# A change to a kernel

A Trainium2 kernel in Tile. Each change is traced through the code before it is run; then its result is given, and at the end why.

## The inputs

From the reference program:

~~~python
D_MODEL = 2048
BATCH = 1
SEQ = 128
DEPTH = 1
DEC_BATCH = 1
DEC_SEQ = 256
PAST_LEN = 128
GRID_W = 64
CHUNK = 128
EPS = 1e-6
M_HEADS = 4
M_DK = 256
M_DV = 256
M_WIDTH = M_HEADS * M_DV
R_HEADS = 8
R_DK = 128
R_DV = 128
R_WIDTH = R_HEADS * R_DV
ROPE_BASE = 10000.0
ROPE_FREQS = R_DK // 4
S_HEADS = 16
S_P = 64
S_GROUPS = 2
S_N = 128
S_WIDTH = S_HEADS * S_P
CONV_W = 4
CONV_CH = S_WIDTH + 2 * S_GROUPS * S_N
D_FF = 4 * D_MODEL
N_BRANCH = 3
IN_SIZES = (M_HEADS * M_DK, M_HEADS * M_DK, M_WIDTH, M_WIDTH, 2 * M_HEADS, 2 * M_HEADS,
            R_HEADS * R_DK, R_HEADS * R_DK, R_WIDTH, R_WIDTH,
            S_WIDTH, CONV_CH, 2 * S_HEADS,
            N_BRANCH * D_MODEL)
IN_COLS = sum(IN_SIZES)
kernel_name = "hybrid_mlstm_retnet_ssd_diffusion_step"
_first_inputs = setup_inputs
_narrow_inputs = setup_inputs
~~~

The reference program's inputs, by name, type and shape:

~~~text
x_prompt: float32 [1, 128, 2048]
x_sample: float32 [1, 256, 2048]
c: float32 [1, 2048]
state_mlstm_C: float32 [1, 1, 2, 4, 256, 256]
state_mlstm_n: float32 [1, 1, 2, 4, 256]
state_mlstm_m: float32 [1, 1, 2, 4]
state_ret: float32 [1, 1, 2, 8, 128, 128]
state_ssd: float32 [1, 1, 2, 16, 64, 128]
c_ctx: float32 [2048]
w_mod: float32 [1, 2048, 12288]
b_mod: float32 [1, 12288]
norm_mix_g: float32 [1, 2048]
norm_mlp_g: float32 [1, 2048]
w_in: float32 [1, 2048, 16944]
m_igate_b: float32 [1, 2, 4]
m_fgate_b: float32 [1, 2, 4]
m_norm_g: float32 [1, 1024]
r_decay: float32 [1, 2, 8]
r_norm_g: float32 [1, 1024]
s_conv_w: float32 [1, 4, 1536]
s_conv_b: float32 [1, 1536]
s_dt_bias: float32 [1, 2, 16]
s_a_log: float32 [1, 2, 16]
s_d: float32 [1, 16]
s_norm_g: float32 [1, 1024]
w_br_m: float32 [1, 1024, 2048]
w_br_r: float32 [1, 1024, 2048]
w_br_s: float32 [1, 1024, 2048]
w_out: float32 [1, 2048, 2048]
w_ff1: float32 [1, 2048, 8192]
w_ff2: float32 [1, 8192, 2048]
final_norm_g: float32 [2048]
~~~

## The kernel

This version passes the check below. Parts that the changes do not touch are left out, as marked.

~~~python
from collections import deque
from contextlib import ExitStack
import concourse.bass as bass
import concourse.tile as tile
from concourse import mybir
from concourse._compat import with_exitstack
F32 = mybir.dt.float32
F32R = mybir.dt.float32r
AF = mybir.ActivationFunctionType
ALU = mybir.AluOpType
PSUM = bass.MemoryType.PSUM
DRAM = bass.MemoryType.DRAM
D = 2048
T = 384
KT = D // 128
DFF = 8192
EPS = 1e-6
MQ, MK, MV, MO, MI = 0, 1024, 2048, 3072, 4096
RQ, RK, RV, RG = 4112, 5136, 6160, 7184
SZ, SX, SDT, GL = 8208, 9232, 10768, 10800
GRP = ((0, 0, 128), (1, 128, 384))
CW = {}
CWID = 0
for _n, _s in (("ident", 128), ("wkp", 2), ("sel2", 2), ("mm", 1), ("dm", 1), ("dmm", 1), ("sgn", 1), ("eps", 2),
               ("triU", 128), ("triL", 128), ("relF", 128), ("relB", 128), ("bigF", 128), ("bigB", 128),
               ("pqF", 128), ("pqB", 128), ("cosq", 128), ("sinq", 128), ("cosk", 128), ("sink", 128), ("ones", 128)):
    CW[_n] = (CWID, _s)
    CWID += _s
CW0 = CW["triU"][0]
class Block:
# ... lines 31 to 36 stand in the diff
                norm_mlp_g, w_in, m_igate_b, m_fgate_b, m_norm_g, r_decay, r_norm_g, s_conv_w, s_conv_b,
                s_dt_bias, s_a_log, s_d, s_norm_g, w_br_m, w_br_r, w_br_s, w_out, w_ff1, w_ff2,
                final_norm_g, y_prompt, y_sample, new_C, new_n, new_m, new_ret, new_ssd):
    nc = tc.nc
    act, dve, pool, pe, sp = nc.scalar, nc.vector, nc.gpsimd, nc.tensor, nc.sync
    RAWB, SPB = 6, 3
    class Pool:
        def __init__(self, name, side="left", space=None):
            self.st = ExitStack()
            kw = {"space": space} if space is not None else {"side": side, "reuse_waits": "tile"}
            self.p = self.st.enter_context(tc.tile_pool(name=name, bufs=1, **kw))
        def __call__(self, shape, name, bufs=1, tag=None, dt=F32):
            return self.p.tile(shape, dt, name=name, tag=tag or name, bufs=bufs)
        def close(self):
            self.st.close()
    psum = Pool("psum", space=PSUM)
    dram = Pool("dram", space=DRAM)
    cst = Pool("cst")
    strm = Pool("strm")
# ... lines 56 to 62 stand in the diff
        return strm([128, 1024], "raw", bufs=RAWB)
    def r3(ap, a):
        return ap.rearrange("p (a b) -> p a b", a=a)
    def rnd(out, in_, **kw):
        act.activation(out=out, in_=in_, func=AF.Copy, **kw)
    def tt(eng, out, a, b, op):
        eng.tensor_tensor(out=out, in0=a, in1=b, op=op)
    def bcast(ap, axis, n):
        u = ap.unsqueeze(axis)
        s = list(u.shape)
        s[axis] = n
        return u.to_broadcast(s)
    def mm(out, l, r, start=True, stop=True):
        pe.matmul(out, l, r, start=start, stop=stop)
    def tp(out, in_):
        n = in_.shape[0]
        pe.transpose(out, in_, ident[0:n, 0:n])
    raw_list, unit_list = [], []
    raws, splits, done = {}, {}, set()
    pos = {"raw": 0, "split": 0, "used": 0}
# ... lines 83 to 92 stand in the diff
            unit_list.append((blk, len(raw_list) - 1, k0, uk))
            tune["due"] += tune["rate"]
            if mods and tune["due"] >= 1:
                m = mods.popleft()
                tune["due"] -= 3 if m[2] == 7 else 1
                raw_list.append((mod_src(*m), 2))
                unit_list.append((Block("M", m, None, KT), len(raw_list) - 1, 0, 1))
    def raw_done(i):
        done.add(i)
        while pos["used"] in done:
            done.discard(pos["used"])
            pos["used"] += 1
    def emit_raws():
        while pos["raw"] < min(len(raw_list), pos["used"] + RAWB):
            src, nk = raw_list[pos["raw"]]
            t = raw_tile()
            sp.dma_start(out=r3(t, nk), in_=src)
            raws[pos["raw"]] = t
            pos["raw"] += 1
    def emit_splits(n):
        while pos["split"] < min(n, len(unit_list)):
            i = pos["split"]
            blk, ri, k0, uk = unit_list[i]
# ... lines 116 to 119 left out
            if blk.kind != "M":
                s = raws.pop(ri)
                hi = strm([128, 1024], "whi", bufs=SPB, dt=F32R)
                lo = strm([128, 1024], "wlo", bufs=SPB, dt=F32R)
                rnd(hi, s)
                tt(dve, lo, s, hi.bitcast(F32), ALU.subtract)
                splits[i] = (r3(hi, uk), r3(lo, uk))
                raw_done(ri)
            pos["split"] += 1
    def flush_evac():
        for b in pend_evac:
            b.evac(b.ps)
            b.ps = None
            if b.post:
                b.post()
        pend_evac.clear()
    def later(n, fn):
        delayed.append([n, fn])
    def run_delayed(everything=False):
        cur = delayed[:]
        delayed.clear()
        for e in cur:
            e[0] -= 1
            if e[0] <= 0 or everything:
                e[1]()
            else:
                delayed.append(e)
    def bg_steps(n):
        while n and bg:
            try:
                next(bg[0])
                n -= 1
            except StopIteration:
                bg.popleft()
# ... lines 154 to 202 stand in the diff
    def K(n):
        o, s = CW[n]
        return cp[:, o:o + s]
    ident, ones = K("ident"), K("ones")
    start = Pool("start", "right")
    xt = start([128, 3, D], "xt")
    xsrc = [x_prompt[0], x_sample[0, 0:128], x_sample[0, 128:256]]
    crow = start([32, 128], "crow")
    vr1 = start([64, 128], "vr1")
    def rows(v):
        return v.rearrange("(a b) -> a b", b=128)
    sp.dma_start(out=crow[0:16], in_=rows(c_ctx))
    sp.dma_start(out=crow[16:32], in_=rows(c[0]))
    sp.dma_start(out=cp[:, 0:CW0], in_=cpack[:, 0:CW0])
    for i in range(3):
        sp.dma_start(out=xt[:, i], in_=xsrc[i])
    for o, v in ((0, norm_mix_g[0]), (16, norm_mlp_g[0]), (32, b_mod[0, 0:D]), (48, b_mod[0, D:2 * D])):
        sp.dma_start(out=vr1[o:o + 16], in_=rows(v))
# ... lines 221 to 231 left out
    def load_later(dst, src):
        later_loads.append(lambda: sp.dma_start(out=dst, in_=src))
    cs = cst([128, KT, 32], "cs")
    pool.memset(cs, 0.0)
    zero = cs[0:1].bitcast(mybir.dt.bfloat16)[:, :, 32:64]
    zcol = cs[0:1].bitcast(mybir.dt.bfloat16).rearrange("p k (m e) -> p (k m) e", e=8)[:, :, 4]
    pt = bank()
    tp(pt[:, 0:32], crow)
    for v in range(2):
        act.activation(out=cs[:, :, v], in_=pt[:, 16 * v:16 * v + 16], func=AF.Silu)
    pt = bank()
    tp(pt[:, 0:64], vr1)
# ... lines 244 to 246 left out
    dve.tensor_scalar(out=b_sc, in0=b_sc, scalar1=1.0, scalar2=None, op0=ALU.add)
# ... lines 248 to 251 left out
    def take_vectors(vr2, vr3):
        p = bank()
        tp(p[:, 0:84], vr2)
        tp(p[:, 84:100], vr3)
        dve.tensor_copy(out=vec[:, 64:164], in_=p[:, 0:100])
    scr_mod = dram([2, 2, D], "scr_mod")
    macc = cst([128, 2, 512], "macc")
    dq = deque()
    def mod_src(m, q, r):
        o = m * D + 512 * q
        return w_mod[0, 256 * r:256 * r + 256, o:o + 512].rearrange("(k p) f -> p k f", p=128)
    def mod_init(m, q):
        o = m * D + 512 * q
        for v in range(2):
            sp.dma_start(out=macc[0:1, v], in_=b_mod[0:1, o:o + 512])
# ... lines 267 to 270 left out
    def mod_tile(m, q, r, t, ri):
        t = r3(t, 2)
        def op(kk, v):
            dve.scalar_tensor_tensor(out=macc[:, v], in0=t[:, kk], scalar=cs[:, 2 * r + kk, v:v + 1], in1=macc[:, v],
                                     op0=ALU.mult, op1=ALU.add)
        def last():
            op(1, 1)
            raw_done(ri)
        dq.extend((lambda: op(0, 0), lambda: op(0, 1), lambda: op(1, 0), last))
        if r == 7:
            dq.extend((None, lambda: mod_end(m, q)))
    def mod_end(m, q):
        p = bank()
        if m in (3, 4):
            for j in range(4):
                for v in range(2):
                    mm(p[:, 2 * j + v:2 * j + v + 1], macc[:, v, 128 * j:128 * j + 128], ones[:, 0:1])
            kk = slice(4 * q, 4 * q + 4)
            pv = r3(p[:, 0:8], 4)
            if m == 3:
                dve.tensor_copy(out=shF[:, kk], in_=pv)
            else:
                dve.scalar_tensor_tensor(out=scF[:, kk], in0=pv, scalar=1.0, in1=bcast(gmlp[:, kk], 2, 2),
                                         op0=ALU.add, op1=ALU.mult)
        else:
            for v in range(2):
                mm(p[32 * v:32 * v + 32], ones[:, 0:32], macc[:, v])
            row = macc[0:64, 0]
            act.copy(out=row, in_=p[0:64])
            for v in range(2):
                later(1, lambda v=v: sp.dma_start(out=scr_mod[0 if m == 2 else 1, v:v + 1, 512 * q:512 * q + 512],
# ... lines 302 to 316 left out
    for i in range(3):
        act.activation(out=junk[:, D * i:D * i + D], in_=xt[:, i], func=AF.Square, accum_out=ss[:, i:i + 1])
    act.activation(out=rst, in_=ss, func=AF.Sqrt, scale=1.0 / D, bias=K("eps")[:, 0:1])
    dve.reciprocal(out=rst, in_=rst)
    scA, shA, scF, shF = (cst([128, KT, 2], n) for n in ("scA", "shA", "scF", "shF"))
# ... lines 322 to 328 left out
    for g, (k0, n) in enumerate(groups):
        seq = [("m", (g, m, hf), w_mod[0, 1024 * hf:1024 * hf + D // n, m * D + 128 * k0:m * D + 128 * k0 + 128 * n], KT // n)
               for m in (1, 0) for hf in range(n)]
        ws = [("w", (g, u), w_in[0, 128 * k0:128 * k0 + 128 * n, GL + D + 1024 // n * u:GL + D + 1024 // n * u + 1024 // n], n)
              for u in range(2 * n)]
        todo.extend(seq + ws if n == 1 else seq[0:2] + ws[0:2] + seq[2:4] + ws[2:4])
    def st_pump():
        while todo and held[todo[0][0]] < (4 if todo[0][0] == "m" else RAWB):
            kind, key, src, nk = todo.popleft()
            held[kind] += 1
            t = start([128, 2048], "mraw", bufs=4) if kind == "m" else raw_tile()
            sp.dma_start(out=r3(t, nk), in_=src.rearrange("(k p) f -> p k f", p=128))
            (mraw if kind == "m" else wraw)[key] = r3(t, nk)
    def st_scale(g):
        k0, n = groups[g]
        xi = xt[:, :, 128 * k0:128 * k0 + 128 * n]
        tt(pool, xi, xi, bcast(rst, 2, 128 * n), ALU.mult)
    def st_gemv(g, m):
# ... lines 347 to 349 left out
        if m == 1:
            mps[g] = bank("gemv")
        o = 0 if m else 128 * n
        for hf in range(n):
            t = mraw.pop((g, m, hf))
            nk = KT // n
            for kk in range(nk):
                k = nk * hf + kk
                q = k % 4
                mm(mps[g][32 * q:32 * q + 32, o:o + 128 * n], cs[:, k], t[:, kk], k < 4, k >= 12)
            held["m"] -= 1
        if m == 0:
            p = mps.pop(g)
            mps[g] = macc[:, g % 2, 0:256 * n]
            act.copy(out=mps[g], in_=p[:, 0:256 * n])
# ... lines 365 to 367 left out
    def st_vec(g):
        if g >= NG:
            return
        k0, n = groups[g]
        r = mps.pop(g)
        p = bank()
        for j in range(2 * n):
            mm(p[:, 2 * j:2 * j + 2], r[:, 128 * j:128 * j + 128], K("sel2"))
        kk = slice(k0, k0 + n)
        tt(dve, scA[:, kk], r3(p[:, 0:2 * n], n), bcast(b_sc[:, kk], 2, 2), ALU.add)
        tt(dve, scA[:, kk], scA[:, kk], bcast(gmix[:, kk], 2, 2), ALU.mult)
        tt(dve, shA[:, kk], r3(p[:, 2 * n:4 * n], n), bcast(b_sh[:, kk], 2, 2), ALU.add)
    def st_build(g):
        if g >= NG:
            return
        k0, n = groups[g]
        for k in range(k0, k0 + n):
            p = bank()
            for c_ in range(3):
                tp(p[:, 128 * c_:128 * c_ + 128], xt[:, c_, 128 * k:128 * k + 128])
            t = start([128, T], "ht", bufs=2)
            for v, a, b in GRP:
                if k % 2:
                    act.activation(out=t[:, a:b], in_=p[:, a:b], func=AF.Identity, scale=scA[:, k, v:v + 1],
                                   bias=shA[:, k, v:v + 1])
                else:
                    dve.tensor_scalar(out=t[:, a:b], in0=p[:, a:b], scalar1=scA[:, k, v:v + 1],
                                      scalar2=shA[:, k, v:v + 1], op0=ALU.mult, op1=ALU.add)
            rnd(hhi[:, k], t)
            tt(dve, hlo[:, k], t, hhi[:, k].bitcast(F32), ALU.subtract)
    def st_split(i):
# ... lines 399 to 403 left out
        s_ = wraw.pop((g, u))
        hi = strm([128, n, w], "whi", bufs=SPB, dt=F32R)
        lo = strm([128, n, w], "wlo", bufs=SPB, dt=F32R)
        rnd(hi, s_)
        tt(dve, lo, s_, hi.bitcast(F32), ALU.subtract)
        wsp[i] = (hi, lo)
        held["w"] -= 1
        st_pump()
    def st_half(i, half):
        g, u = units[i]
        k0, n = groups[g]
        if half:
            st_split(i + 2)
        wh, wl = wsp[i]
        nc_ = 8 // n
        for c_ in range(nc_ // 2 * half, nc_ // 2 * half + nc_ // 2):
            p = gbank()[:, 0:T]
            q = slice(128 * c_, 128 * c_ + 128)
            for kk in range(n):
                k = k0 + kk
                mm(p, wh[:, kk, q], hhi[:, k], kk == 0, False)
                mm(p, wh[:, kk, q], hlo[:, k], False, False)
                mm(p, wl[:, kk, q], hhi[:, k], False, kk == n - 1)
            a = acc[:, nc_ * u + c_]
            if g == 0:
                act.copy(out=a, in_=p)
            elif n == 1 and c_ % 2:
                t = start([128, T], "at", bufs=2)
                act.copy(out=t, in_=p)
                tt(pool, a, a, t, ALU.add)
            else:
                tt(dve, a, a, p, ALU.add)
# ... lines 436 to 438 left out
    def g_prep(hf):
# ... lines 440 to 444 left out
        for lo_, n, w, o in ((0, 4, 4, 0), (16, 2, 16, 16)):
# ... lines 446 to 448 left out
            rnd(dh, src)
            tt(dve, dl, src, dh.bitcast(F32), ALU.subtract)
        gates_w.append((gh, gl_))
# ... lines 452 to 465 left out
    for g, (k0, n) in enumerate(groups):
# ... lines 467 to 496 left out
    gps = gbank()
    for k in range(KT):
        gh, gl_ = gates_w[k // 8]
        mm(gps[:, 0:T], gh[:, k % 8], hhi[:, k], k == 0, False)
        mm(gps[:, 0:T], gh[:, k % 8], hlo[:, k], False, False)
        mm(gps[:, 0:T], gl_[:, k % 8], hhi[:, k], False, k == KT - 1)
    for r_ in range(2):
        t = raws[r_] = raw_tile()
        sp.dma_start(out=r3(t, 4), in_=w_in[0, 512 * r_:512 * r_ + 512, MQ:MQ + 256].rearrange("(k p) f -> p k f", p=128))
    pos["raw"] = 2
    for j in range(4):
        sp.dma_start(out=scr_g[KT + 4 * j:KT + 4 * j + 4].rearrange("k p t -> p k t"), in_=acc[:, 4 * j:4 * j + 4])
    start.close()
    gt = Pool("gt", "right")
    ypm = Pool("ypm", "right")
    Pm = P["m"] = Pool("pm", "right")
# ... lines 513 to 517 left out
    def gates():
        z = Pm([128, T], "z", bufs=2, tag="W")
        act.activation(out=z, in_=gps[:, 0:T], func=AF.Identity, bias=biasv)
# ... lines 521 to 525 left out
        dve.tensor_scalar(out=zp, in0=z, scalar1=K("sgn"), scalar2=0.0, op0=ALU.mult, op1=ALU.max)
        act.activation(out=u, in_=az, func=AF.Exp, scale=-1.0)
        act.activation(out=alog, in_=alog, func=AF.Exp)
        yield
        dve.tensor_scalar(out=p, in0=u, scalar1=2.0, scalar2=None, op0=ALU.add)
        dve.reciprocal(out=p, in_=p)
# ... lines 532 to 534 left out
        yield
        for n in (15, 13, 11, 9, 7, 5, 3):
            dve.scalar_tensor_tensor(out=p, in0=p, scalar=1.0 / n, in1=s2, op0=ALU.add, op1=ALU.mult)
            if n == 9:
                yield
        dve.scalar_tensor_tensor(out=p, in0=p, scalar=1.0, in1=s, op0=ALU.add, op1=ALU.mult)
# ... lines 541 to 543 left out
        act.copy(out=sh, in_=spl[64:128])
# ... lines 545 to 555 left out
        for c_ in range(3):
# ... lines 557 to 561 left out
        for c_ in range(3):
# ... lines 563 to 565 left out
        act.copy(out=CS, in_=cp_[0:64, 0:T])
# ... lines 567 to 570 left out
        for c_ in range(3):
# ... lines 572 to 607 left out
        sp.dma_start(out=scr[0], in_=TT)
        sp.dma_start(out=scr[1], in_=E)
        sp.dma_start(out=scr[2], in_=CS)
        sp.dma_start(out=scr3, in_=e3[:, 0:3])
# ... lines 612 to 638 left out
        sp.dma_start(out=asc, in_=scr3.partition_broadcast(128))
# ... lines 640 to 680 left out
        for c_ in range(3):
# ... lines 682 to 685 left out
        act.copy(out=ktok[:, 2], in_=b1[:, 0:256])
        yield
        sT = bank()
        for c_ in range(3):
# ... lines 690 to 735 left out
        for c_ in range(3):
# ... lines 737 to 762 left out
        dve.reciprocal(out=sq[:, 0:3], in_=sq[:, 0:3])
# ... lines 764 to 780 left out
    mods.extend((m, q, r) for m, q in quarters for r in range(8))
    mod_begin()
    tune.update(rate=0.6, pops=3)
# ... lines 784 to 790 left out
        p_ = bank()
# ... lines 792 to 804 left out
    for h in range(4):
        strip(W, MO + 256 * h, KT, h_op, m_evac_o(h), pre=drain if h == 3 else None, post=m_end if h == 3 else None)
# ... lines 807 to 810 left out
    def s_conv(j):
        def f(ps):
            Ps = P["s"]
            acs = []
            for i in range(2):
# ... lines 816 to 822 left out
                act.activation(out=ac, in_=xp[:, 0:387], func=AF.Identity, scale=convw[:, 0, ct:ct + 1],
                               bias=convb[:, ct:ct + 1])
# ... lines 825 to 841 left out
    def s_scan(g):
# ... lines 843 to 879 left out
        def outs(c_):
# ... lines 881 to 888 left out
            if c_:
                for d in range(2):
# ... lines 891 to 894 left out
                    tt(pool, yo, yo, t, ALU.add)
        h0 = Ps([128, 2, 4, 128], "h0", tag="ys_")
        hT = Ps([128, 2, 2, 512], "hT")
        for d in range(2):
            for j in range(4):
                hh = 8 * g + 2 * j
                sp.dma_start(out=h0[:, d, j], in_=state_ssd[0, 0, d, hh:hh + 2].rearrange("h p n -> (h p) n"))
# ... lines 902 to 905 left out
        for c_ in range(3):
            q = slice(128 * c_, 128 * c_ + 128)
            p_ = bank()
            for j in range(4):
                tp(p_[:, 128 * j:128 * j + 128], xc[g][:, j, q])
            act.copy(out=xtok[:, c_], in_=p_)
        yield
        p_ = bank()
        cb = bank()
        for c_ in range(3):
            q = slice(128 * c_, 128 * c_ + 128)
            tp(p_[:, q], BT[:, q])
            mm(cb[:, q], BT[:, q], CT[:, q])
        dve.tensor_copy(out=btok, in_=r3(p_[:, 0:T], 3))
        cbm = Ps([128, 2, T], "cbm")
        for d, tri in ((0, "triU"), (1, "triL")):
            tt(dve, r3(cbm[:, d], 3), r3(cb[:, 0:T], 3), bcast(K(tri), 1, 3), ALU.mult)
        yield
        for d in range(2):
            p_ = bank()
            for j in range(4):
                tp(p_[:, 128 * j:128 * j + 128], h0[:, d, j])
            act.copy(out=hT[:, d, 0], in_=p_)
        xws = []
        for a in range(2):
            for d in range(2):
                xw = Ps([128, 512], "xw", bufs=4, tag="t2")
                tt(pool, r3(xw, 8), r3(xtok[:, a * (1 + d)], 8), bcast(wdt[:, a * (1 + d), hd[d]], 2, 64), ALU.mult)
                xws.append(xw)
        yield
        for d in range(2):
            p_ = bank()
            for j in range(4):
                mm(p_[:, 128 * j:128 * j + 128], xws[d][:, 128 * j:128 * j + 128], btok[:, 0])
            so = Ps([128, 4, 128], "so", bufs=4, tag="t2")
            act.copy(out=so, in_=r3(p_, 4))
            for j in range(4):
                hh = 8 * g + 2 * j
                later(1, lambda d=d, j=j, hh=hh, so=so: sp.dma_start(
                    out=new_ssd[0, 0, d, hh:hh + 2].rearrange("h p n -> (h p) n"), in_=so[:, j]))
        pipe(0)
        yield
        for d in range(2):
            p_ = bank()
            mm(p_, btok[:, 1 + d], xws[2 + d])
            tt(pool, r3(hT[:, d, 1], 8), r3(hT[:, d, 0], 8), bcast(asc[:, hd[d], 1 + d], 2, 64), ALU.mult)
            tt(dve, hT[:, d, 1], hT[:, d, 1], p_, ALU.add)
        pipe(1)
        yield
        ys = Ps([128, 3, 512], "ys_")
        for n in range(2, 8):
            pipe(n)
            yield
        for j in range(4):
            p_ = bank()
            i = 4 * g + j
            for c_ in range(3):
                tp(p_[:, 128 * c_:128 * c_ + 128], ys[:, c_, 128 * j:128 * j + 128])
            act.copy(out=y_s[:, i], in_=p_[:, 0:T])
            if j % 2:
                yield
    def s_evac_z(j):
        def f(ps):
# ... lines 969 to 972 left out
            for i in range(2):
# ... lines 974 to 978 left out
                act.activation(out=sqs if ct == 0 else s2, in_=y_s[:, ct], func=AF.Square)
                if ct:
                    tt(pool, sqs, sqs, s2, ALU.add)
                pool.tensor_scalar(out=y_s[:, ct], in0=y_s[:, ct], scalar1=gs[:, ct:ct + 1], scalar2=None, op0=ALU.mult)
        return f
    def s_end():
        p_ = bank()
        mm(p_[:, 0:T], ones, SS["sqs"])
        run_delayed(True)
        P["s"].close()
        P["hl"] = Pool("hl", "right")
        Rs = P["Rs"] = P["hl"]([128, T], "Rs")
        act.activation(out=Rs, in_=p_[:, 0:T], func=AF.Sqrt, scale=1.0 / 1024, bias=K("eps")[:, 0:1])
        dve.reciprocal(out=Rs, in_=Rs)
        P["yhi"] = P["hl"]([128, 8, T], "yhi", dt=F32R)
        P["ylo"] = [None] * 8
        P["r"] = Pool("pr", "right")
        r_begin()
        yield
    tune["rate"] = 0.0
    strip(W, SX + 1024, KT, h_op, s_conv(4))
    strip(W, SX + 1280, KT, h_op, s_conv(5))
    for j in range(4):
        strip(W, SX + 256 * j, KT, h_op, s_conv(j))
    ahead = set((1, j) for j in range(8))
    def gate_ahead(b, j, pool_, tag):
        def f(ps):
            for i in range(2):
                sg = P[pool_]([128, T], "ga_", bufs=2, tag=tag)
                act.activation(out=sg, in_=ps[i][:, 0:T], func=AF.Sigmoid)
                later(1, lambda i=i, sg=sg: sp.dma_start(out=scr_g[b * KT + 2 * j + i], in_=sg))
        ahead.add((b, j))
        strip(W, GL + b * D + 256 * j, KT, h_op, f)
    tune.update(rate=0.25, pops=2)
    for j in range(4):
        gate_ahead(0, j, "s", "ac")
    for j in range(4):
        strip(W, SZ + 256 * j, KT, h_op, s_evac_z(j), pre=drain if j == 3 else None, post=(lambda: bg.append(s_end())) if j == 3 else None)
    RR = {}
    def r_begin():
# ... lines 1019 to 1022 left out
        for d in range(2):
            act.activation(out=RR["wk"][:, 8 * d:8 * d + 8], in_=lg[:, 8 * d:8 * d + 8], func=AF.Exp,
                           scale=K("wkp")[:, d:d + 1])
        act.activation(out=RR["g128"], in_=lg, func=AF.Exp, scale=128.0)
    def r_tok(ps):
        return [ps[0][:, 0:256], ps[0][:, 256:512], ps[1][:, 0:256]]
    def r_evac_qk(p, which):
        def f(ps):
# ... lines 1031 to 1033 left out
            act.activation(out=t[:, 0], in_=src[0], func=AF.Copy, scale=1.0 if which == "q" else 128.0 ** -0.5)
            for c_ in (1, 2):
                cos, sin = (K(n + which)[:, 64 * c_ - 64:64 * c_] for n in ("cos", "sin"))
                t1, t2 = Pr([128, 4, 64], "rt1"), Pr([128, 4, 64], "rt2")
                s4 = src[c_].rearrange("p (a b) -> p a b", b=64)
                tt(dve, t1, s4, bcast(cos, 1, 4), ALU.mult)
                tt(dve, t2, s4, bcast(sin, 1, 4), ALU.mult)
                o4 = t[:, c_].rearrange("p (h x b) -> p h x b", h=2, x=2)
                t1v, t2v = (x.rearrange("p (h x) b -> p h x b", x=2) for x in (t1, t2))
                tt(pool, o4[:, :, 0], t1v[:, :, 0], t2v[:, :, 1], ALU.subtract)
                tt(pool, o4[:, :, 1], t1v[:, :, 1], t2v[:, :, 0], ALU.add)
            heads.setdefault(p, {})[which] = t
        return f
    def r_evac_v(p):
        def f(ps):
            t = P["r"]([128, 3, 256], "vtok", bufs=2)
            src = r_tok(ps)
            for c_ in range(3):
                act.copy(out=t[:, c_], in_=src[c_])
            heads[p]["v"] = t
            bg.append(r_scan(p))
        return f
    def r_scan(p):
        Pr = P["r"]
        Hd = heads.pop(p)
        qt, kt, v = Hd["q"], Hd["k"], Hd["v"]
        s0 = Pr([128, 2, 2, 128], "s0")
        for hh in range(2):
            for d in range(2):
                sp.dma_start(out=s0[:, hh, d], in_=state_ret[0, 0, d, 2 * p + hh])
        o = Pr([128, 2, T], "o")
        rs = Pr([128, 8], "rs")
        for hh in range(2):
            h = 2 * p + hh
            hs = slice(128 * hh, 128 * hh + 128)
            Dm, e2 = Pr([128, 128], "Dm"), Pr([128, 128], "e2", tag="PT")
            act.activation(out=Dm, in_=K("relF"), func=AF.Exp, scale=lg[:, h:h + 1])
            act.activation(out=e2, in_=K("relB"), func=AF.Exp, scale=lg[:, 8 + h:9 + h])
            tt(pool, Dm, Dm, K("triU"), ALU.mult)
            tt(pool, e2, e2, K("triL"), ALU.mult)
            tt(pool, Dm, Dm, e2, ALU.add)
            wq = Pr([128, 2, 128], "wq")
            for d, n in ((0, "pqF"), (1, "pqB")):
                act.activation(out=wq[:, d], in_=K(n), func=AF.Exp, scale=lg[:, 8 * d + h:8 * d + h + 1])
            qT, kT = Pr([128, T], "qT"), Pr([128, T], "kT")
            for src, dst in ((qt, qT), (kt, kT)):
                p_ = bank()
                for c_ in range(3):
                    tp(p_[:, 128 * c_:128 * c_ + 128], src[:, c_, hs])
                act.copy(out=dst, in_=p_[:, 0:T])
            yield
            sT = bank()
            for c_ in range(3):
                q = slice(128 * c_, 128 * c_ + 128)
                mm(sT[:, q], kT[:, q], qT[:, q])
# ... lines 1089 to 1093 left out
            u = bank()
            vw = Pr([128, 2, 2, 128], "vw")
            for d in range(2):
                for a, c_ in ((0, 0), (1, 1 + d)):
                    act.activation(out=vw[:, d, a], in_=v[:, c_, hs], func=AF.Copy,
                                   scale=RR["wk"][:, 8 * d + h:8 * d + h + 1])
            yield
            for d in range(2):
                for a, c_ in ((0, 0), (1, 1 + d)):
                    i = 2 * a + d
                    mm(u[:, 128 * i:128 * i + 128], kt[:, c_, hs], vw[:, d, a])
            so = Pr([128, 2, 128], "so", bufs=2)
            act.copy(out=so, in_=r3(u[:, 0:256], 2))
            s1 = Pr([128, 2, 128], "s1")
            for d in range(2):
                later(1, lambda d=d, so=so, h=h: sp.dma_start(out=new_ret[0, 0, d, h], in_=so[:, d]))
                dve.scalar_tensor_tensor(out=s1[:, d], in0=s0[:, hh, d], scalar=RR["g128"][:, 8 * d + h:8 * d + h + 1],
                                         in1=u[:, 256 + 128 * d:384 + 128 * d], op0=ALU.mult, op1=ALU.add)
            yield
            op = bank()
            for c_ in range(3):
                q = slice(128 * c_, 128 * c_ + 128)
                mm(op[:, q], PT[:, q], v[:, c_, hs], True, c_ == 0)
                if c_:
                    for d in range(2):
                        S = s0[:, hh, d] if c_ == 1 + d else s1[:, d]
                        mm(op[:, q], qs[:, d, 128 * c_ - 128:128 * c_], S, False, d == 1)
            act.copy(out=o[:, hh], in_=op[:, 0:T])
            yield
# ... lines 1123 to 1125 left out
            dve.tensor_reduce(out=rh, in_=r3(jk, 3), axis=mybir.AxisListType.X, op=ALU.add)
            act.activation(out=rh, in_=rh, func=AF.Sqrt, scale=1.0 / 128, bias=K("eps")[:, 0:1])
            dve.reciprocal(out=rh, in_=rh)
            tt(pool, r3(o[:, hh], 3), r3(o[:, hh], 3), bcast(rh, 2, 128), ALU.mult)
        yield
        yield
        for hh in range(2):
            i = 2 * p + hh
            p_ = bank()
            for c_ in range(3):
                tp(p_[:, 128 * c_:128 * c_ + 128], o[:, hh, 128 * c_:128 * c_ + 128])
            RR[i] = P["hl"]([128, T], "y_r", tag="ylo%d" % i)
            act.activation(out=RR[i], in_=p_[:, 0:T], func=AF.Copy, scale=gr[:, i:i + 1])
        yield
    def y_split(i, src):
        rnd(P["yhi"][:, i], src)
        if P["ylo"][i] is None:
            P["ylo"][i] = P["hl"]([128, T], "ylo%d" % i, dt=F32R)
        tt(dve, P["ylo"][i], src, P["yhi"][:, i].bitcast(F32), ALU.subtract)
# ... lines 1145 to 1152 left out
    def r_end():
        run_delayed(True)
        P["r"].close()
        P["g"] = Pool("pg", "right")
# ... lines 1157 to 1159 left out
    tune.update(rate=0.25, pops=2)
    for p in range(4):
        strip(W, RQ + 256 * p, KT, h_op, r_evac_qk(p, "q"), "B2")
        strip(W, RK + 256 * p, KT, h_op, r_evac_qk(p, "k"), "B2")
        strip(W, RV + 256 * p, KT, h_op, r_evac_v(p), "B2")
    for p in range(4):
        strip(W, RG + 256 * p, KT, h_op, r_evac_g(p), pre=drain if p == 3 else None, post=r_end if p == 3 else None)
# ... lines 1167 to 1170 left out
    def g_load(n):
        if n < len(seq) and seq[n] in ahead:
# ... lines 1173 to 1175 left out
            sp.dma_start(out=sg, in_=scr_g[o:o + 2].rearrange("k p t -> p k t"))
# ... lines 1177 to 1182 left out
    def b_evac(n):
        def f(ps):
            b, j = seq[n]
            mg, sg = P["mg"], GG.pop(n)
            for i in range(2):
# ... lines 1188 to 1192 left out
                else:
                    tt(dve, sg[:, i], ps[i][:, 0:T], sg[:, i], ALU.mult)
                    tt(pool, mg[:, k], mg[:, k], sg[:, i], ALU.add)
            g_load(n + 2)
        return f
    def load_branch(src):
        def g():
            for i in range(0, 8, 2):
                y_split(i, src[:, i])
                y_split(i + 1, src[:, i + 1])
                if i < 6:
                    yield
        drain()
        bg.append(g())
        bg_steps(1)
    def mh_begin():
        hp.close()
        P["mh"] = Pool("mh", "left")
# ... lines 1211 to 1213 left out
            mg_split(k)
    def mg_split(k):
        rnd(P["mhi"][:, k], P["mg"][:, k])
        tt(dve, P["mlo"][:, k], P["mg"][:, k], P["mhi"][:, k].bitcast(F32), ALU.subtract)
    def merged_end():
        mg_split(14)
        mg_split(15)
        P["g"].close()
        P["hl"].close()
        P["ys"].close()
        ypm.close()
        gt.close()
        x2_begin()
    tune.update(rate=0.6, pops=3)
    after = {7: lambda: load_branch(y_m), 15: lambda: load_branch(P["y_s"]), 23: merged_end}
    for n, (b, j) in enumerate(seq):
        if (b, j) not in ahead:
# ... lines 1231 to 1237 stand in the diff
        for i in range(3):
            sp.dma_start(out=x2[:, i], in_=xsrc[i])
        P["o"] = Pool("po", "right")
        ga = P["ga"] = P["o"]([128, 2, D], "ga")
        for v in range(2):
            sp.dma_start(out=ga[:, v], in_=scr_mod[0, v].partition_broadcast(128))
        P["sso"] = P["o"]([128, 3, 4], "sso")
        P["r2"] = P["o"]([128, 3], "r2")
        dve.memset(P["r2"], 1.0)
        P["xa"] = P["o"]([128, KT, T], "xa")
    def m_op(k):
        return P["mhi"][:, k], P["mlo"][:, k]
    def o_evac(n):
# ... lines 1251 to 1314 stand in the diff
        return P["h2i"][:, k], P["h2l"][:, k]
    def a_op(k):
        return P["ahi"][:, k], P["alo"][:, k]
    def f1_evac(j):
        def f(ps):
            for i in range(2):
                k = 2 * j + i
                t = P["f"]([128, T], "tr", bufs=2, tag="t2")
                act.activation(out=t, in_=ps[i][:, 0:T], func=AF.Relu)
                tt(pool, t, t, t, ALU.mult)
                rnd(P["ahi"][:, k], t)
                tt(dve, P["alo"][:, k], t, P["ahi"][:, k].bitcast(F32), ALU.subtract)
        return f
    def f2_evac(fc, n):
# ... lines 1329 to 1345 stand in the diff
        P["fg"] = P["e"]([128, D], "fg")
        sp.dma_start(out=P["fg"], in_=final_norm_g.partition_broadcast(128))
    def gf_load():
        print("mods left", len(mods), len(dq))
        while dq:
            pop_mods(1)
        run_delayed(True)
        for v in range(2):
# ... lines 1354 to 1380 stand in the diff
    P["x"].close()
    strm.close()
    cst.close()
    dram.close()
    psum.close()
_INS = ["x_prompt", "x_sample", "c", "state_mlstm_C", "state_mlstm_n", "state_mlstm_m", "state_ret", "state_ssd",
        "c_ctx", "w_mod", "b_mod", "norm_mix_g", "norm_mlp_g", "w_in", "m_igate_b", "m_fgate_b", "m_norm_g",
        "r_decay", "r_norm_g", "s_conv_w", "s_conv_b", "s_dt_bias", "s_a_log", "s_d", "s_norm_g", "w_br_m",
        "w_br_r", "w_br_s", "w_out", "w_ff1", "w_ff2", "final_norm_g"]
_OUTS = [((1, 128, 2048), "float32"), ((1, 256, 2048), "float32"), ((1, 1, 2, 4, 256, 256), "float32"),
         ((1, 1, 2, 4, 256), "float32"), ((1, 1, 2, 4), "float32"), ((1, 1, 2, 8, 128, 128), "float32"),
         ((1, 1, 2, 16, 64, 128), "float32")]
def _constants():
    import numpy as np
    f = np.float32
    cp = np.zeros((128, CWID), f)
    def put(n, v):
# ... lines 1398 to 1400 left out
    put("ident", j == i)
# ... lines 1402 to 1409 left out
    put("ones", 1.0)
# ... lines 1411 to 1421 left out
    put("mm", (p < 64) & (r < 4))
# ... lines 1423 to 1426 left out
    put("eps", EPS)
    return cp
def kernel(**inputs):
# ... lines 1430 to 1436 left out
    for name in ["cpack"] + _INS:
        a = _constants() if name == "cpack" else _np.ascontiguousarray(inputs[name])
        arrays[f"in_{name}_dram"] = a
        args.append(nc.dram_tensor(f"in_{name}_dram", a.shape, _mybir.dt.from_np(a.dtype), kind="ExternalInput").ap())
    for i, (shape, dtype) in enumerate(_OUTS):
        dt = _mybir.dt.from_np(_np.dtype(dtype))
        args.append(nc.dram_tensor(f"out_{i}_dram", shape, dt, kind="ExternalOutput").ap())
# ... lines 1444 to 1448 left out
~~~

## The check

Each version is built for the chip and then run in the instruction-level simulator with its race detector on. The run must end, and the outputs must be finite and agree with the reference within bounds. A version can fail by a data race, a semaphore race, a deadlock, NaN or inf, wrong values, a read of memory that it has not written, or a refusal by the build. The simulator fills memory that was never written with NaN and refuses most reads of bytes that still belong to an earlier tile. Tile gives a tile its slot at its first write; tiles of one tag take their slots in the order in which the code first writes them, while other ready work may be reordered; a deadlock over slots is found when the kernel is built.

## Change 1, to the kernel above

~~~diff
--- before.py
+++ after.py
@@ -31,6 +31,7 @@
     def __init__(self, kind, operand, evac, kt, post=None, pre=None, sync=False):
         self.kind, self.operand, self.evac, self.kt = kind, operand, evac, kt
         self.post, self.pre, self.sync, self.ps, self.pops = post, pre, sync, None, 0
+        self.work, self.hold = [], 0
 @with_exitstack
 def hybrid_step(ctx: ExitStack, tc: tile.TileContext, cpack, x_prompt, x_sample, c, state_mlstm_C,
                 state_mlstm_n, state_mlstm_m, state_ret, state_ssd, c_ctx, w_mod, b_mod, norm_mix_g,
@@ -56,7 +57,7 @@
     hp = Pool("hp")
     P = {}
     def bank(name="sb"):
-        return psum([128, 512], name, bufs=3, tag="s")
+        return psum([128, 512], name, bufs=4, tag="s")
     def gbank(name="gb"):
         return psum([128, 512], name, bufs=4, tag="g")
     def raw_tile():
@@ -83,10 +84,10 @@
     pend_evac, bg, delayed = [], deque(), []
     tune = {"bg": 1, "rate": 0.0, "due": 0.0, "pops": 3}
     mods = deque()
-    def strip(w, c0, kt, operand, evac, kind="A", row0=0, post=None, pre=None, sync=False):
+    def strip(w, c0, kt, operand, evac, kind="A", row0=0, post=None, pre=None, sync=False, hold=0):
         uk, ncol = (2, 512) if kind == "B5" else (4, 256)
         blk = Block(kind, operand, evac, kt, post, pre, sync)
-        blk.pops = tune["pops"]
+        blk.pops, blk.hold = tune["pops"], hold
         for k0 in range(0, kt, uk):
             a = row0 + k0 * 128
             raw_list.append((w[a:a + uk * 128, c0:c0 + ncol].rearrange("(k p) f -> p k f", p=128), uk))
@@ -154,49 +155,58 @@
     def drain():
         while bg:
             bg_steps(1)
+    def products(blk):
+        n = blk.kt - 1
+        if blk.kind == "A":
+            for k, wh, wl in blk.work:
+                ah, al = blk.operand(k)
+                for cc in range(2):
+                    o, q = blk.ps[cc][:, 0:T], slice(128 * cc, 128 * cc + 128)
+                    mm(o, wh[:, q], ah, k == 0, False)
+                    mm(o, wh[:, q], al, False, False)
+                    mm(o, wl[:, q], ah, False, k == n)
+        elif blk.kind == "B2":
+            for k, wh, wl in blk.work:
+                ah, al = blk.operand(k)
+                for t in range(3):
+                    o, q = blk.ps[t // 2][:, 256 * (t % 2):256 * (t % 2) + 256], slice(128 * t, 128 * t + 128)
+                    mm(o, ah[:, q], wh, k == 0 and t == 2, False)
+                    mm(o, ah[:, q], wl, False, False)
+                    mm(o, al[:, q], wh, False, k == n and t > 0)
+        else:
+            for t in range(3):
+                o, q = blk.ps[t], slice(128 * t, 128 * t + 128)
+                for k, wh, wl in blk.work:
+                    ah, al = blk.operand(k)
+                    mm(o, ah[:, q], wh, k == 0, False)
+                    mm(o, ah[:, q], wl, False, False)
+                    mm(o, al[:, q], wh, False, k == n)
     def run_units():
         for i, (blk, ri, k0, uk) in enumerate(unit_list):
+            if k0 == 0 and blk.sync:
+                flush_evac()
             emit_splits(i + SPB)
             emit_raws()
             run_delayed()
-            if k0 == 0 and blk.sync:
-                flush_evac()
             if k0 == 0 and blk.pre:
                 blk.pre()
             if blk.kind == "M":
                 mod_tile(*blk.operand, raws.pop(ri), ri)
                 continue
-            else:
-                wh, wl = splits.pop(i)
-                if k0 == 0:
-                    blk.ps = [gbank(), gbank()] + ([bank()] if blk.kind == "B5" else [])
-                    if blk.kind == "B2":
-                        mm(blk.ps[0], zcol, zero, True, False)
-                for kk in range(uk):
-                    k = k0 + kk
-                    ah, al = blk.operand(k)
-                    first, last = k == 0, k == blk.kt - 1
-                    if blk.kind == "A":
-                        for cc in range(2):
-                            o, cs_ = blk.ps[cc][:, 0:T], slice(128 * cc, 128 * cc + 128)
-                            mm(o, wh[:, kk, cs_], ah, first, False)
-                            mm(o, wh[:, kk, cs_], al, False, False)
-                            mm(o, wl[:, kk, cs_], ah, False, last)
-                    else:
-                        for t_ in range(3):
-                            ts_ = slice(128 * t_, 128 * t_ + 128)
-                            if blk.kind == "B5":
-                                o, st = blk.ps[t_], first
-                            else:
-                                o = blk.ps[t_ // 2][:, 256 * (t_ % 2):256 * (t_ % 2) + 256]
-                                st = first and t_ == 2
-                            mm(o, ah[:, ts_], wh[:, kk], st, False)
-                            mm(o, ah[:, ts_], wl[:, kk], False, False)
-                            mm(o, al[:, ts_], wh[:, kk], False, last and (t_ > 0 or blk.kind == "B5"))
+            wh, wl = splits.pop(i)
+            end = k0 + uk == blk.kt
+            if k0 == 0:
+                blk.ps = [gbank(), gbank()] + ([bank()] if blk.kind == "B5" else [])
+                if blk.kind == "B2":
+                    mm(blk.ps[0], zcol, zero, True, False)
+            blk.work.extend((k0 + kk, wh[:, kk], wl[:, kk]) for kk in range(uk))
+            if end or not blk.hold or k0 + blk.hold * uk < blk.kt:
+                products(blk)
+                blk.work = []
             bg_steps(tune["bg"])
             pop_mods(blk.pops)
             flush_evac()
-            if k0 + uk == blk.kt:
+            if end:
                 pend_evac.append(blk)
         flush_evac()
     cp = cst([128, CWID], "cp")
@@ -1231,7 +1241,7 @@
             strip(W, GL + b * D + 256 * j, KT, h_op, g_evac(n), post=mh_begin if n == 23 else None)
         strip((w_br_m, w_br_r, w_br_s)[b][0], 256 * j, 8, y_op, b_evac(n), post=after.get(n))
     print("mods left", len(mods))
-    tune.update(rate=0.4, pops=3)
+    tune.update(rate=0.5, pops=3)
     def x2_begin():
         P["x"] = Pool("px", "right")
         x2 = P["x2"] = P["x"]([128, 3, D], "x2")
@@ -1251,64 +1261,91 @@
         def f(ps):
             x2, ga = P["x2"], P["ga"]
             q = slice(512 * n, 512 * n + 512)
-            if n == 3:
-                act.activation(out=P["r2"], in_=P["r2"], func=AF.Sqrt)
             for i in range(3):
                 t = P["o"]([128, 512], "to", bufs=3)
                 tt(dve, t, ps[i], ga[:, min(i, 1), q], ALU.mult)
-                tt(dve if n == 3 else pool, x2[:, i, q], x2[:, i, q], t, ALU.add)
+                tt(pool, x2[:, i, q], x2[:, i, q], t, ALU.add)
                 act.activation(out=t, in_=x2[:, i, q], func=AF.Square, accum_out=P["sso"][:, i, n:n + 1])
-            if n < 3:
-                bg.append(x2_turn(n))
+            bg.append(x2_turn(n))
         return f
-    def turn(k):
-        p_ = bank()
-        for i in range(3):
-            tp(p_[:, 128 * i:128 * i + 128], P["x2"][:, i, 128 * k:128 * k + 128])
+    def turn(k, p):
         for v, a, b in GRP:
-            act.activation(out=P["xa"][:, k, a:b], in_=p_[:, a:b], func=AF.Copy, scale=scF[:, k, v:v + 1])
+            act.activation(out=P["xa"][:, k, a:b], in_=p[:, a:b], func=AF.Copy, scale=scF[:, k, v:v + 1])
     def x2_turn(n):
         for k in range(4 * n, 4 * n + 4):
             yield
-            turn(k)
-    def norm2():
-        drain()
-        o, x2, r = P["o"], P["x2"], P["r2"]
-        dve.tensor_reduce(out=r, in_=P["sso"], axis=mybir.AxisListType.X, op=ALU.add)
-        act.activation(out=r, in_=r, func=AF.Sqrt, scale=1.0 / D, bias=K("eps")[:, 0:1])
-        dve.reciprocal(out=r, in_=r)
+            p = bank()
+            for i in range(3):
+                tp(p[:, 128 * i:128 * i + 128], P["x2"][:, i, 128 * k:128 * k + 128])
+            turn(k, p)
+    def o_last(ps):
+        x2, ga, o, r = P["x2"], P["ga"], P["o"], P["r2"]
+        q = slice(1536, D)
+        act.activation(out=r, in_=r, func=AF.Sqrt)
+        tb = [gbank(), gbank(), bank(), bank()]
+        rbp = bank()
         dg = o([128, 3, 128], "dg2")
-        for i in range(3):
-            dve.tensor_scalar(out=dg[:, i], in0=ident, scalar1=r[:, i:i + 1], scalar2=None, op0=ALU.mult)
-        for k in (12, 13):
-            turn(k)
-        p_ = bank()
-        mm(p_[:, 0:T], ones, dg.rearrange("p a b -> p (a b)"))
+        def close_tokens(i):
+            t = o([128, 512], "to", bufs=3)
+            tt(dve, t, ps[i], ga[:, min(i, 1), q], ALU.mult)
+            tt(dve, x2[:, i, q], x2[:, i, q], t, ALU.add)
+            act.activation(out=t, in_=x2[:, i, q], func=AF.Square, accum_out=P["sso"][:, i, 3:4])
+            for j in range(4):
+                tp(tb[j][:, 128 * i:128 * i + 128], x2[:, i, 1536 + 128 * j:1664 + 128 * j])
+        def scale_tokens(i):
+            c_ = r[:, i:i + 1]
+            dve.tensor_reduce(out=c_, in_=P["sso"][:, i], axis=mybir.AxisListType.X, op=ALU.add)
+            act.activation(out=c_, in_=c_, func=AF.Sqrt, scale=1.0 / D, bias=K("eps")[:, 0:1])
+            dve.reciprocal(out=c_, in_=c_)
+            dve.tensor_scalar(out=dg[:, i], in0=ident, scalar1=c_, scalar2=None, op0=ALU.mult)
+            mm(rbp[:, 128 * i:128 * i + 128], ones, dg[:, i])
+        close_tokens(0)
+        close_tokens(1)
+        scale_tokens(0)
+        close_tokens(2)
+        scale_tokens(1)
+        scale_tokens(2)
         rb = o([128, T], "rb")
-        dve.tensor_copy(out=rb, in_=p_[:, 0:T])
         P["mh"].close()
         P["h2"] = Pool("h2", "left")
         hi = P["h2i"] = P["h2"]([128, KT, T], "h2i", dt=F32R)
         lo = P["h2l"] = P["h2"]([128, KT, T], "h2l", dt=F32R)
         xa = P["xa"]
-        for k in range(KT):
-            tt(pool if k % 2 else dve, xa[:, k], xa[:, k], rb, ALU.mult)
-            for v, a, b in GRP:
-                act.activation(out=hi[:, k, a:b], in_=xa[:, k, a:b], func=AF.Identity, bias=shF[:, k, v:v + 1])
-                dve.scalar_tensor_tensor(out=lo[:, k, a:b], in0=xa[:, k, a:b], scalar=shF[:, k, v:v + 1],
-                                         in1=hi[:, k, a:b].bitcast(F32), op0=ALU.add, op1=ALU.subtract)
-            if k < 2:
-                turn(14 + k)
-        o.close()
-        P["f"] = Pool("pf", "right")
-        P["gf"] = P["f"]([128, 2, D], "gf")
-        P["ahi"] = P["f"]([128, KT, T], "ahi", dt=F32R)
-        P["alo"] = P["f"]([128, KT, T], "alo", dt=F32R)
-        P["ssf"] = P["f"]([128, 3, 4], "ssf")
-        P["rf"] = P["f"]([128, 3], "rf")
-        dve.memset(P["rf"], 1.0)
+        def make(ks):
+            for k in ks:
+                if k % 2:
+                    tt(pool, xa[:, k], xa[:, k], rb, ALU.mult)
+                else:
+                    tt(dve, xa[:, k], xa[:, k], rbp[:, 0:T], ALU.mult)
+                if k == 0:
+                    act.copy(out=rb, in_=rbp[:, 0:T])
+                for v, a, b in GRP:
+                    act.activation(out=hi[:, k, a:b], in_=xa[:, k, a:b], func=AF.Identity, bias=shF[:, k, v:v + 1])
+                    dve.scalar_tensor_tensor(out=lo[:, k, a:b], in0=xa[:, k, a:b], scalar=shF[:, k, v:v + 1],
+                                             in1=hi[:, k, a:b].bitcast(F32), op0=ALU.add, op1=ALU.subtract)
+        def rest():
+            for j in range(4):
+                turn(12 + j, tb[j])
+            make(range(6, 10))
+            yield
+            make(range(10, 14))
+            yield
+            make(range(14, 16))
+            o.close()
+            P["f"] = Pool("pf", "right")
+            P["gf"] = P["f"]([128, 2, D], "gf")
+            P["ahi"] = P["f"]([128, KT, T], "ahi", dt=F32R)
+            P["alo"] = P["f"]([128, KT, T], "alo", dt=F32R)
+            P["ssf"] = P["f"]([128, 3, 4], "ssf")
+            P["rf"] = P["f"]([128, 3], "rf")
+            dve.memset(P["rf"], 1.0)
+            yield
+        make(range(6))
+        bg.append(rest())
     for n in range(4):
-        strip(w_out[0], 512 * n, KT, m_op, o_evac(n), "B5", post=norm2 if n == 3 else None)
+        if n == 3:
+            tune["rate"] = 0.0
+        strip(w_out[0], 512 * n, KT, m_op, o_last if n == 3 else o_evac(n), "B5")
     print("mods left", len(mods))
     tune.update(rate=1.0, pops=5)
     def h2_op(k):
@@ -1329,17 +1366,34 @@
         def f(ps):
             x2 = P["x2"]
             q = slice(512 * n, 512 * n + 512)
-            if fc == 3 and n == 3:
-                act.activation(out=P["rf"], in_=P["rf"], func=AF.Sqrt)
             for i in range(3):
                 t = P["f"]([128, 512], "t2", bufs=2)
                 tt(dve, t, ps[i], P["gf"][:, min(i, 1), q], ALU.mult)
-                tt(dve if fc == 3 and n == 3 else pool, x2[:, i, q], x2[:, i, q], t, ALU.add)
+                tt(pool, x2[:, i, q], x2[:, i, q], t, ALU.add)
                 if fc == 3:
                     act.activation(out=t, in_=x2[:, i, q], func=AF.Square, accum_out=P["ssf"][:, i, n:n + 1])
-                    if n < 3:
-                        tt(pool, x2[:, i, q], x2[:, i, q], P["fg"][:, q], ALU.mult)
+                    tt(pool, x2[:, i, q], x2[:, i, q], P["fg"][:, q], ALU.mult)
         return f
+    def f2_last(ps):
+        x2, r = P["x2"], P["rf"]
+        q = slice(1536, D)
+        dst = [y_prompt[0], y_sample[0, 0:128], y_sample[0, 128:256]]
+        act.activation(out=r, in_=r, func=AF.Sqrt)
+        for i in range(3):
+            c_ = r[:, i:i + 1]
+            t = P["f"]([128, 512], "t2", bufs=2)
+            tt(dve, t, ps[i], P["gf"][:, min(i, 1), q], ALU.mult)
+            tt(dve, x2[:, i, q], x2[:, i, q], t, ALU.add)
+            act.activation(out=t, in_=x2[:, i, q], func=AF.Square, accum_out=P["ssf"][:, i, 3:4])
+            dve.tensor_reduce(out=c_, in_=P["ssf"][:, i], axis=mybir.AxisListType.X, op=ALU.add)
+            act.activation(out=c_, in_=c_, func=AF.Sqrt, scale=1.0 / D, bias=K("eps")[:, 0:1])
+            dve.reciprocal(out=c_, in_=c_)
+            rnd(x2[:, i, 0:1024], x2[:, i, 0:1024], scale=c_)
+            dve.tensor_scalar(out=x2[:, i, 1024:1536], in0=x2[:, i, 1024:1536], scalar1=c_, scalar2=None, op0=ALU.mult)
+            dve.scalar_tensor_tensor(out=x2[:, i, q], in0=x2[:, i, q], scalar=c_, in1=P["fg"][:, q],
+                                     op0=ALU.mult, op1=ALU.mult)
+            for a, b in ((0, 1024), (1024, D)):
+                sp.dma_start(out=dst[i][:, a:b], in_=x2[:, i, a:b])
     def h2_end():
         P["h2"].close()
         P["e"] = Pool("pe", "left")
@@ -1354,27 +1408,14 @@
             sp.dma_start(out=P["gf"][:, v], in_=scr_mod[1, v].partition_broadcast(128))
     for fc in range(4):
         for j in range(8):
+            tune.update(rate=1.0 if j else 0.0, pops=5 if j else 0)
             strip(w_ff1[0], 2048 * fc + 256 * j, KT, h2_op, f1_evac(j), sync=fc == 0 and j == 0,
                   pre=gf_load if fc == 0 and j == 7 else None, post=h2_end if fc == 3 and j == 7 else None)
         for n in range(4):
-            strip(w_ff2[0], 512 * n, KT, a_op, f2_evac(fc, n), "B5", row0=2048 * fc)
+            end = fc == 3 and n == 3
+            strip(w_ff2[0], 512 * n, KT, a_op, f2_last if end else f2_evac(fc, n), "B5", row0=2048 * fc, hold=3 if end else 0)
     print("mods left", len(mods))
     run_units()
-    x2, r = P["x2"], P["rf"]
-    dve.tensor_reduce(out=r, in_=P["ssf"], axis=mybir.AxisListType.X, op=ALU.add)
-    act.activation(out=r, in_=r, func=AF.Sqrt, scale=1.0 / D, bias=K("eps")[:, 0:1])
-    dve.reciprocal(out=r, in_=r)
-    dst = [y_prompt[0], y_sample[0, 0:128], y_sample[0, 128:256]]
-    for i in (1, 0, 2):
-        if i == 1:
-            rnd(x2[:, i, 0:1536], x2[:, i, 0:1536], scale=r[:, i:i + 1])
-        else:
-            dve.tensor_scalar(out=x2[:, i, 0:1536], in0=x2[:, i, 0:1536], scalar1=r[:, i:i + 1], scalar2=None, op0=ALU.mult)
-        dve.scalar_tensor_tensor(out=x2[:, i, 1536:D], in0=x2[:, i, 1536:D], scalar=r[:, i:i + 1], in1=P["fg"][:, 1536:D],
-                                 op0=ALU.mult, op1=ALU.mult)
-    for i in (0, 1, 2):
-        for a, b in ((0, 1536), (1536, D)):
-            sp.dma_start(out=dst[i][:, a:b], in_=x2[:, i, a:b])
     run_delayed(True)
     P["e"].close()
     P["f"].close()
~~~

### Trace

1. The diff, in order.
 - `Block` gains `work` and `hold`.
 - `bank` goes from 3 to 4 slots of tag "s" (PSUM); `gbank` stays at 4 of tag "g".
 - `strip` gains `hold`.
 - `products` replaces the inline matmuls, and the sync `flush_evac` moves ahead of `emit_splits`.
 - The rate for w_out goes from 0.4 to 0.5, and to 0.0 for its strip n == 3.
 - `o_evac`, `turn` and `norm2` become `o_last` with a background generator `rest`, using 2 "g" banks and 3 "s" banks.
 - `f2_last` replaces the tail after `run_units`.
 - The ff1 strips with j == 0 get rate 0.0 and pops 0; the last w_ff2 strip gets `hold=3`.

2. PSUM banks. Every PSUM tile printed is [128, 512] fp32, one 2 KiB bank. Tags "s" 4 plus "g" 4 make 8, and the Trainium skill's PSUM page gives 8 banks per partition. It fits with nothing spare.

3. `products`. For "A" the three matmuls per k and cc keep their order, start at k == 0 and stop at k == n. For "B2" the start falls only on k == 0 and t == 2, the first write to `ps[1]`; `ps[0]` is opened by `mm(blk.ps[0], zcol, zero, True, False)`. For "B5" each t has its own bank, so moving t outside leaves one start per bank. Within each bank the order of sums is the old one.

4. Does `hold=3` overrun the three "whi" slots? uk = 2 and kt = 16, so `k0 + blk.hold * uk < blk.kt` holds for k0 = 0..8 and fails at 10. Units k0 = 10, 12, 14 wait for `end`. At k0 = 10 `emit_splits(i + 3)` has split exactly those three. It is the last strip, so `min(n, len(unit_list))` stops a fourth. No slot is asked for while held.

5. Banks in `o_last`. `ps` holds 2 "g" and 1 "s"; `tb` takes 2 "g" and 2 "s"; `rbp` takes the fourth "s". Is a leftover `x2_turn(2)` still in `bg`? It is appended after unit 0 of strip 3 and needs 5 steps; units 1 to 7 give 7. So nothing else wants "s". The next ff1 strip j = 0 takes 2 "g" slots, those of `ps[0]` and `ps[1]`, whose last reads are in `close_tokens`. Strip j = 1 takes the slots of `tb[0]`, `tb[1]`, read in the first step of `rest`, emitted earlier. With pops 0 no `mod_end` asks for an "s" bank meanwhile. No slot cycle appears.

6. Operands of ff1 strip j = 0. Unit 0 reads k 0..3, and `make(range(6))` is already emitted. Its bg step emits 6..9, unit 1 reads 4..7; then 10..13 before unit 2's 8..11; then 14, 15 before unit 3's 12..15. `P["f"]` is made in the third step, before `f1_evac(0)` at strip j = 1. `turn(12 + j, tb[j])` precedes `make` of 12..15. Pool instructions there read `xa` and `rb` in SBUF, not PSUM; even k reads `rbp` with the Vector engine. All legal.

7. `f2_last`. Each token tile multiplies columns 0..1535 by `c_`; those already carry `fg` from `f2_evac`, and the last 512 get it in the final instruction. `P["rf"]` is memset before its first Sqrt. Values are the old ones.

8. The changed rates move the "M" units. Who needs them? `gf_load` runs as `pre` of ff1 j = 7 at fc = 0, empties `dq`, and loads `scr_mod[1, v]` whole. Are all m = 5 quarters in the unit list before that point? `strip` appends an "M" unit when `due >= 1` and subtracts 1, or 3 at r == 7. One quarter of 8 units costs 10. m = 2..5 with 4 quarters each (512 of 2048 columns) is 16 quarters, 128 units. The last unit is appended once the accumulated rate reaches 150 + 7 + 1 = 158.

9. Accumulated rate up to w_out. Units per strip are 4 for KT = 16 and 2 for kt = 8.
 - Rate 0.6 on MQ, MK, MV, MO: 16 strips, 64 units, 38.4. The strip loops for MQ, MK and MV are left out, but their column widths fix 12 strips.
 - Rate 0.0 on the six SX strips.
 - Rate 0.25 on 4 `gate_ahead` and 4 SZ strips: 32 units, 8.
 - Rate 0.25 on 16 R strips: 64 units, 16.
 - Rate 0.6 on 24 branch strips (48 units) and the 24 − 12 gate strips not in `ahead` (48 units): 57.6.

 The sum is 120, the cost of 12 quarters. The list of `quarters` is left out, but the last four must be m = 5, because `shF`, `scF` and `ga` are all read by the end of w_out.

10. The passing code as a test of the count: 32 w_out units at 0.4 give 132.8, then 1.0 per ff1 unit. 158 is reached at the 26th ff1 unit. Strips j = 0..6 hold 28, so the last quarter is in before `gf_load`. The count agrees with a version that passes.

11. The changed code: w_out strips 0..2 are 24 units at 0.5, giving 12, and strip 3 gives 0: total 132. Strip j = 0 of ff1 gives 0. Strips j = 1..6 give 24: total 156. The last quarter's r = 0 needs 151, r = 5 needs 156, r = 6 needs 157, r = 7 needs 158. So at least r = 6 and r = 7 are appended behind units of strip j = 7, after the unit whose `pre` is `gf_load`.

12. Does anything in `gf_load` wait for them? `while dq: pop_mods(1)` runs only operations already queued by `mod_tile`; r = 6 and 7 have not reached `mod_tile`. `mod_end` is queued only `if r == 7`. `run_delayed(True)` has no store for that quarter. So `sp.dma_start(out=P["gf"][:, v], in_=scr_mod[1, v].partition_broadcast(128))` reads 512 columns per v that no instruction has written; their store comes later in program order, and Tile orders it after this read. The print in `gf_load` cannot warn, since `mods` is emptied while the strips are listed, before `run_units`.

13. Remaining: the moved sync flush only brings `o_last` ahead of split emission, and split i + 2 reuses the slot of unit i − 1, whose products are already emitted. It closes.

14. Weighing: slots, banks and operand order close in steps 2 to 7. The one fault found is certain on every schedule: the gate vector of the final residual is loaded before its last quarter exists. The remaining doubt is a rate set in left-out lines that would add 2 units, though step 10 fits the printed ones. The read of unwritten DRAM comes first, ahead of any NaN in y, so a read of memory never written is the forecast.

Verdict before the run: it reads memory that it has not written, or goes out of bounds (chance of passing: 18 in 100).

### Result

The version produced NaN or inf.

~~~text
NonfiniteError: scr_mod_107 has 65536 nan elements, 25%
~~~

## Trying a fix

Step 11 found this fault: the m = 5 quarter's units r = 6 and 7 come behind `gf_load`. The message's 65536 elements of `scr_mod` are 128 partitions by 512 columns, and 25% is one quarter of the broadcast row. Two more units of rate are needed before strip j = 7; w_out can supply them.

~~~diff
--- before.py
+++ after.py
@@ -1242,5 +1242,5 @@
         strip((w_br_m, w_br_r, w_br_s)[b][0], 256 * j, 8, y_op, b_evac(n), post=after.get(n))
     print("mods left", len(mods))
-    tune.update(rate=0.5, pops=3)
+    tune.update(rate=0.65, pops=3)
     def x2_begin():
         P["x"] = Pool("px", "right")
~~~

w_out strips 0 to 2 now add 24 × 0.65 = 15.6, so the total is 135.6, and 159.6 after ff1 strips 1 to 6. The needed 158 is passed at the 23rd of those 24 units, ahead of `gf_load`, which then drains `dq` and stores the quarter. The quiet strips stay at rate 0.0. The new risk is more pending raw tiles at three pops per unit, or a fault behind the NaN; both look small. Chance of passing: 84 in 100.

The patched version passed the check.

The run confirms that the load in `gf_load` now meets written data, in the simulator; the patched version was not run on a chip. The patch cures the fault, since the missing units now come first. It keeps w_out strip n == 3 and ff1 strip j == 0 at rate 0.0, and pays with more "M" units in w_out strips 0 to 2: they add 15.6, against 12 in change 1 and 12.8 over all four strips before it. The order still rests on a count, partly over left-out lines, with 1.6 to spare. The ff1 rate for j = 1 to 6 was another place, not tried; `strip` appends at most one "M" unit per weight unit, so above rate 1.0 the accumulated rate alone does not give the position.

## Why change 1 failed

The rule is that a load sees only stores that come before it in program order. Here the pacing in `strip` sets that order: a quarter's store exists only once its r == 7 unit has queued `mod_end`. Before the change, rate 0.4 on all 32 w_out units and 1.0 from j == 0 kept the load behind it.

A chip would be harmed too, by the code: the gate would take whatever the DRAM held (not run).

The trace in hindsight. The forecast was right about the cause. The message reports it as NaN in `scr_mod`, where step 14 expected "a read of memory never written"; the simulator's NaN fill makes these one event.

Steps 11 and 12 decided it, and they hold. Steps 8 and 9 rested on left-out lines for the 16 quarters, their order and the rate on MQ, MK and MV; the message's 25% supports them, since exactly one quarter of four is missing. The patched version keeps the slots, banks and hold of steps 2 to 7 and passes, which settles those for the simulator.

To carry over. When a change alters the rates or the strips that pace background work, add up the accumulated rate again to every point that consumes that work's result, here the load in `gf_load`; draining a queue there does not help for units not yet reached.
